# A change to a kernel

A Trainium2 kernel in Tile. Each change is traced through the code before it is run; then its result is given, and at the end why.

## The inputs

From the reference program:

~~~python
D_MODEL = 1024
BATCH = 1
SEQ = 256
DEPTH = 2
MIX_WIDTH = D_MODEL
GM_HEADS = 4
GM_WIDTH = MIX_WIDTH // 2
GM_HEAD_DIM = GM_WIDTH // GM_HEADS
GM_CHUNK = 128
GLA_HEADS = 4
GLA_WIDTH = MIX_WIDTH - GM_WIDTH
GLA_DV = GLA_WIDTH // GLA_HEADS
GLA_KEY_WIDTH = GLA_WIDTH // 2
GLA_DK = GLA_KEY_WIDTH // GLA_HEADS
GLA_GATE_RANK = 16
GLA_TAU = 16.0
GLA_CHUNK = 64
IN_COLS = 2 * GM_WIDTH + 2 * GLA_KEY_WIDTH + 2 * GLA_WIDTH + GLA_GATE_RANK
D_FF = 2816
N_EXPERTS = 8
TOP_K = 2
D_FF_EXPERT = 3584
N_DENSE = (DEPTH + 1) // 2
N_MOE = DEPTH // 2
LN_EPS = 1e-5
RMS_EPS = 1e-6
DEEPNORM_ALPHA = (2 * DEPTH) ** 0.25
DEEPNORM_BETA = (8 * DEPTH) ** -0.25
kernel_name = 'hybrid_gmlp_gla_deepnorm_moe'
_drawn_inputs = setup_inputs
def setup_inputs(seed: int = 0) -> dict:
    key = jax.random.key(seed)
    ks = jax.random.split(key, 22)
    nrm = jax.random.normal
    f32 = jnp.float32
    D = D_MODEL
    return {
        'x': nrm(ks[0], (BATCH, SEQ, D), f32),
        'w_in': nrm(ks[1], (DEPTH, D, IN_COLS), f32) * D ** -0.5,
        'gm_ws': nrm(ks[2], (DEPTH, GM_HEADS, GM_CHUNK, GM_CHUNK), f32) * GM_CHUNK ** -0.5,
        'gm_bs': 1.0 + 0.1 * nrm(ks[3], (DEPTH, GM_HEADS, GM_CHUNK), f32),
        'gm_ln_g': 1.0 + 0.1 * nrm(ks[4], (DEPTH, GM_WIDTH), f32),
        'gm_ln_b': 0.02 * nrm(ks[5], (DEPTH, GM_WIDTH), f32),
        'gla_wa2': nrm(ks[6], (DEPTH, GLA_GATE_RANK, GLA_KEY_WIDTH), f32) * GLA_GATE_RANK ** -0.5,
        'gla_ba': 0.1 * nrm(ks[7], (DEPTH, GLA_KEY_WIDTH), f32),
        'gla_norm_g': 1.0 + 0.1 * nrm(ks[8], (DEPTH, GLA_WIDTH), f32),
        'w_out': nrm(ks[9], (DEPTH, MIX_WIDTH, D), f32) * MIX_WIDTH ** -0.5 * DEEPNORM_BETA,
        'ln_mix_g': 1.0 + 0.1 * nrm(ks[10], (DEPTH, D), f32),
        'ln_mix_b': 0.02 * nrm(ks[11], (DEPTH, D), f32),
        'ffn_w_gate': nrm(ks[12], (N_DENSE, D, D_FF), f32) * D ** -0.5,
        'ffn_w_up': nrm(ks[13], (N_DENSE, D, D_FF), f32) * D ** -0.5,
        'ffn_w_down': nrm(ks[14], (N_DENSE, D_FF, D), f32) * D_FF ** -0.5 * DEEPNORM_BETA,
        'router_w': nrm(ks[15], (N_MOE, D, N_EXPERTS), f32) * D ** -0.5,
        'exp_w_gate': nrm(ks[16], (N_MOE, N_EXPERTS, D, D_FF_EXPERT), f32) * D ** -0.5,
        'exp_w_up': nrm(ks[17], (N_MOE, N_EXPERTS, D, D_FF_EXPERT), f32) * D ** -0.5,
        'exp_w_down': nrm(ks[18], (N_MOE, N_EXPERTS, D_FF_EXPERT, D), f32) * D_FF_EXPERT ** -0.5 * DEEPNORM_BETA,
        'ln_ffn_g': 1.0 + 0.1 * nrm(ks[19], (DEPTH, D), f32),
        'ln_ffn_b': 0.02 * nrm(ks[20], (DEPTH, D), f32),
    }
def setup_inputs(seed=0):
    import zlib
    import numpy as np
    out = dict(_drawn_inputs(seed))
    spreads = {}
    factors = {'gm_ln_b': 8.0, 'gla_ba': 5.099}
    for name, (base, spread) in spreads.items():
        noise = np.random.default_rng([zlib.crc32(name.encode()), seed]).standard_normal(out[name].shape)
        drawn = base * np.exp(spread * noise) if base else spread * noise
        out[name] = __import__('jax').numpy.asarray(drawn.astype(out[name].dtype))
    for name, factor in factors.items():
        out[name] = (out[name] * factor).astype(out[name].dtype)
    return out
~~~

## The kernel

This version passes the check below. Parts that the changes do not touch are left out, as marked.

~~~python
from contextlib import ExitStack
import concourse.bass as bass
import concourse.tile as tile
from concourse import mybir
from concourse.masks import make_identity
from concourse._compat import with_exitstack
F32 = mybir.dt.float32
F32R = mybir.dt.float32r
I32 = mybir.dt.int32
AF = mybir.ActivationFunctionType
ALU = mybir.AluOpType
AX = mybir.AxisListType
P = 128
D = 1024
KT = D // P
DEPTH = 2
H = 4
FF = 2816
FE = 3584
NE = 8
ALPHA = float((2 * DEPTH) ** 0.25)
LN_EPS = 1e-5
RMS_EPS = 1e-6
TAU = 16.0
NS = 15
NR = 6
NC = 3
NQ = 5
LEAD = 18
LEAD_E = 8
@with_exitstack
def trunk(ctx: ExitStack, tc: tile.TileContext, x, w_in, gm_ws, gm_bs, gm_ln_g, gm_ln_b, gla_wa2, gla_ba,
          gla_norm_g, w_out, ln_mix_g, ln_mix_b, ffn_g, ffn_u, ffn_d, router_w, exp_g, exp_u, exp_d,
          ln_ffn_g, ln_ffn_b, out):
    nc = tc.nc
    x = x[0]
    out = out[0]
    const = ctx.enter_context(tc.tile_pool(name="const", bufs=1))
    wt = ctx.enter_context(tc.tile_pool(name="wt", bufs=1))
    act = ctx.enter_context(tc.tile_pool(name="act", bufs=2))
    ps_y = ctx.enter_context(tc.tile_pool(name="psy", bufs=4, space=bass.MemoryType.PSUM))
    ps_w = ctx.enter_context(tc.tile_pool(name="psw", bufs=4, space=bass.MemoryType.PSUM))
    def f4(name, dt=F32, shape=(P, D)):
        return act.tile(list(shape), dt, tag="f4", name=name, bufs=2)
    def s2(name, dt=F32, shape=(P, 512)):
        return act.tile(list(shape), dt, tag="s2", name=name, bufs=13)
    def s1(name, dt=F32, shape=(P, 256)):
        return act.tile(list(shape), dt, tag="s1", name=name, bufs=8)
    def tiny(name, n, dt=F32):
        return act.tile([P, n], dt, tag="tiny", name=name, bufs=16, padded_shape=[P, 32])
    def psy(name, shape=(P, 512), dt=F32):
        return ps_y.tile(list(shape), dt, tag="y", name=name)
    def psw(name, shape=(P, 512), dt=F32):
        return ps_w.tile(list(shape), dt, tag="w", name=name)
    ctx.enter_context(tc.manual_schedule())
    xf = [f4(f"xin{tb}") for tb in range(2)]
    nc.sync.dma_start(xf[0], x[0:P, :])
    warm = const.tile([P, 1], F32, name="warm")
    nc.vector.memset(warm, 0.0)
    nc.scalar.activation(warm, warm, AF.Gelu)
    ident = const.tile([P, P], F32, name="ident")
    make_identity(nc, ident)
    tri = const.tile([P, P], F32, name="tri")
    nc.gpsimd.memset(tri, 1.0 / TAU)
    nc.gpsimd.affine_select(tri, tri, pattern=[[1, P]], compare_op=ALU.is_ge, fill=0.0, base=0,
                            channel_multiplier=-1)
    nc.gpsimd.memset(tri[0:64, 64:128], 0.0)
    suf = const.tile([P, P], F32, name="suf")
    nc.gpsimd.memset(suf, 1.0 / TAU)
    nc.gpsimd.affine_select(suf, suf, pattern=[[-1, P]], compare_op=ALU.is_ge, fill=0.0, base=-1,
                            channel_multiplier=1)
    nc.gpsimd.memset(suf[64:128, 0:64], 0.0)
    cmask = const.tile([P, 2], F32, name="cmask")
    nc.gpsimd.memset(cmask, 0.0)
    nc.gpsimd.memset(cmask[0:64, 0:1], 1.0)
    nc.gpsimd.memset(cmask[64:128, 1:2], 1.0)
    tri_r = const.tile([P, P], F32R, name="tri_r")
    nc.vector.tensor_copy(tri_r, tri)
    suf_r = const.tile([P, P], F32R, name="suf_r")
    nc.vector.tensor_copy(suf_r, suf)
    cind_r = const.tile([P, 2], F32R, name="cind_r")
    nc.vector.tensor_scalar(cind_r, cmask, 1.0 / TAU, None, op0=ALU.mult)
    mask_i = tri.bitcast(I32)
    mhalf = const.tile([P, 4], F32, name="mhalf")
    nc.gpsimd.memset(mhalf, -0.5)
    qbd = []
    scT = []
    for tb in range(2):
        t = const.tile([P, 2, 2, P], F32, name=f"qbd{tb}")
        nc.gpsimd.memset(t, 0.0)
        qbd.append(t)
        t = const.tile([P, H, P], F32, name=f"scT{tb}")
        nc.gpsimd.memset(t, 0.0)
        scT.append(t)
    idle = list(range(NS))
    class Stream:
        def __init__(self):
            self.plan, self.index, self.parts, self.raw, self.held = [], {}, {}, {}, {}
            self.loaded = self.split = self.freed = 0
            self.hold = False
            self.now = self.at = 0
            self.lead, self.reserve = LEAD, NR
        def add(self, key, src, a, b, pieces=1, ticks=4):
            self.index[key] = len(self.plan)
            self.plan.append((src, a, b, pieces, self.at))
            self.at += ticks
        def cols(self, key, w, c0, n, pieces=(1, 1), ticks=None):
            v = w[:, c0:c0 + n].rearrange("(k p) n -> p k n", p=P)
            kk = 2048 // n
            for u in range(KT // kk):
                self.add((*key, u), v[:, u * kk:u * kk + kk, :], kk, n, pieces[u], ticks or kk)
        def rows(self, key, w, r0, ticks=4):
            self.add(key, w[r0:r0 + 256, :].rearrange("(k p) n -> p k n", p=P), 2, D, 1, ticks)
        def slot(self, name, dt, a, b):
            n = idle.pop(0)
            t = wt.tile([P, 2048], dt, tag=f"w{n}", name=name)
            return t[:, 0:a * b].rearrange("p (a b) -> p a b", a=a), n
        def load(self):
            i = self.loaded
            src, a, b, pieces, _ = self.plan[i]
            self.raw[i] = r, _ = self.slot(f"r{i}", F32, a, b)
            n = a // pieces
            for q in range(0, a, n):
                nc.sync.dma_start(r[:, q:q + n, :], src[:, q:q + n, :])
            self.loaded += 1
        def convert(self):
            for _ in self.converting():
                pass
        def converting(self):
            i = self.split
            src, a, b, pieces, _ = self.plan[i]
            if i == self.loaded:
                self.load()
            r, slot = self.raw.pop(i)
            h, sh = self.slot(f"h{i}", F32R, a, b)
            l, sl = self.slot(f"l{i}", F32R, a, b)
            n = a // pieces
            for q in range(0, a, n):
                split(h[:, q:q + n, :], l[:, q:q + n, :], r[:, q:q + n, :])
                yield
            idle.append(slot)
            self.parts[i] = h, l
            self.held[i] = sh, sl
            self.split += 1
        def pump(self, most=100, lead=None):
            lead = lead or self.lead
            while True:
                while self.loaded < len(self.plan) and (
                        len(idle) > 1 + max(0, self.freed + self.reserve - self.split)):
                    self.load()
                if not most or self.split == len(self.plan) or len(idle) < 2:
                    break
                if self.plan[self.split][4] > self.now + lead:
                    break
                self.convert()
                most -= 1
        def get(self, key):
            i = self.index[key]
            while self.split <= i:
                self.convert()
            return self.parts[i]
        def free(self, key):
            assert self.index[key] == self.freed, (key, self.index[key], self.freed)
            self.parts.pop(self.freed)
            idle.extend(self.held.pop(self.freed))
            self.freed += 1
    W = Stream()
    class Task:
        def __init__(self, gen):
            self.gen, self.wait, self.over = gen, 0, False
            side.append(self)
            self.step()
        def step(self):
            try:
                self.wait = next(self.gen)
            except StopIteration:
                self.over = True
        def finish(self):
            while not self.over:
                self.step()
    side = []
    def tick(n=1):
        for _ in range(n):
            for t in list(side):
                if not t.over:
                    t.wait -= 1
                    if t.wait <= 0:
                        t.step()
            side[:] = [t for t in side if not t.over]
            W.now += 1
            W.pump(0 if W.hold else 100)
    def mm3(ps, xh, xl, wh, wl, start, stop):
        nc.tensor.matmul(ps, xh, wh, start=start, stop=False)
        nc.tensor.matmul(ps, xh, wl, start=False, stop=False)
        nc.tensor.matmul(ps, xl, wh, start=False, stop=stop)
    def split(dst_h, dst_l, src):
        nc.scalar.activation(dst_h, src, AF.Copy)
        nc.vector.tensor_tensor(dst_l, src, dst_h.bitcast(F32), op=ALU.subtract)
    def bcast(v, n):
        return v.rearrange("(o n) -> o n", o=1).broadcast_to([P, n])
    def load_gb(g, b, nm):
        r = []
        for v, n in ((g, "g"), (b, "b")):
            r.append([])
            for hf in range(2):
                t = s2(f"{n}{nm}{hf}")
                nc.gpsimd.dma_start(t, bcast(v[hf * 512:hf * 512 + 512], 512))
                r[-1].append(t)
        return r
    def rsqrt(dst, src, eps, n):
        nc.vector.tensor_scalar(dst, src, eps, None, op0=ALU.add)
        nc.gpsimd.tensor_tensor(dst, dst, mhalf[:, 0:n], op=ALU.pow)
    def norm(y, st, gt, bt, nm):
        mv = tiny(f"mv{nm}", 2)
        nc.vector.bn_aggr(mv, st)
        rs = tiny(f"rs{nm}", 1)
        rsqrt(rs, mv[:, 1:2], LN_EPS, 1)
        for hf in range(2):
            s = slice(hf * 512, hf * 512 + 512)
            nc.vector.scalar_tensor_tensor(y[:, s], y[:, s], mv[:, 0:1], gt[hf], op0=ALU.subtract, op1=ALU.mult)
            nc.vector.scalar_tensor_tensor(y[:, s], y[:, s], rs, bt[hf], op0=ALU.mult, op1=ALU.add)
    def to_T(tb, nm, xT):
        xh = act.tile([P, KT, P], F32R, tag="xh", name=f"xh{nm}{tb}")
        xl = act.tile([P, KT, P], F32R, tag="xl", name=f"xl{nm}{tb}")
        xT[tb] = xh, xl
        for hf in range(2):
            tp = psw(f"tp{nm}{tb}{hf}", (P, 4, P))
            for j in range(4):
                c = (hf * 4 + j) * P
                nc.tensor.transpose(tp[:, j, :], xf[tb][:, c:c + P], ident)
            split(xh[:, hf * 4:hf * 4 + 4, :], xl[:, hf * 4:hf * 4 + 4, :], tp)
            if hf == 0:
                yield 2
    def ln_T(py, tb, gb, nm, xT, lag, release):
        W.hold = True
        st = tiny(f"st{nm}{tb}", 12)
        for hf in range(2):
            s = slice(hf * 512, hf * 512 + 512)
# ... lines 239 to 248 left out
    def boundary(mm, py, gb, nm, xT, release=True):
        W.lead = 100
        mm(0)
        W.lead = LEAD
        t0 = Task(ln_T(py, 0, gb, nm, xT, 8, False))
        mm(1)
        t0.finish()
        return Task(ln_T(py, 1, gb, nm, xT, 10, release))
    def products(keys, xT, n, nm, done, ready=None, paired=False):
        if paired:
            for i, key in enumerate(keys):
                ps = [psw(f"{nm}{i}{tb}") for tb in range(2)]
                for u in range(2):
                    wh, wl = W.get((*key, u))
                    for tb in range(2):
                        xh, xl = xT[tb]
                        for j in range(4):
                            k = 4 * u + j
                            mm3(ps[tb], xh[:, k, :], xl[:, k, :], wh[:, j, :], wl[:, j, :], k == 0, k == KT - 1)
                            tick()
                        if u == 1:
                            done(i, tb, ps[tb])
                    W.free((*key, u))
            return
        for tb in range(2):
            if tb == 1 and ready is not None:
                ready.finish()
            for i, key in enumerate(keys):
                p = psw(f"{nm}{i}{tb}")
                kk = 2048 // n
                for u in range(KT // kk):
                    wh, wl = W.get((*key, u))
                    xh, xl = xT[tb]
                    for j in range(kk):
                        k = u * kk + j
                        mm3(p[:, 0:n], xh[:, k, :], xl[:, k, :], wh[:, j, :], wl[:, j, :], k == 0, k == KT - 1)
                        tick()
                    if tb == 1:
                        W.free((*key, u))
                done(i, tb, p)
    def transposed_parts(sg, nm, kt):
        tp = psw(f"th{nm}", (P, 4, P))
        for j in range(kt):
            nc.tensor.transpose(tp[:, j, :], sg[:, j * P:(j + 1) * P], ident)
        ch = act.tile([P, 4, P], F32R, tag="ch", name=f"ch{nm}", bufs=4)
        cl = act.tile([P, 4, P], F32R, tag="cl", name=f"cl{nm}", bufs=4)
        split(ch[:, 0:kt, :], cl[:, 0:kt, :], tp[:, 0:kt, :])
        return ch, cl
    def row_mm(py, key, ck, cl, first, last):
        wh, wl = W.get(key)
        for j in range(2):
            for hf in range(2):
                s = slice(hf * 512, hf * 512 + 512)
                mm3(py[hf], ck[:, j, :], cl[:, j, :], wh[:, j, s], wl[:, j, s], first and j == 0, last and j == 1)
            tick(2)
    wa_h, wa_l, wa2 = [], [], []
    stage = const.tile([P, P], F32, name="stage")
    nc.gpsimd.memset(stage, 0.0)
    cols = const.tile([P, H * DEPTH], F32, name="cols")
    def column_vectors():
        stp = psy("stp", (P, P))
        nc.tensor.transpose(stp, stage, ident)
        nc.vector.tensor_copy(cols, stp[:, 0:H * DEPTH])
    def bs_col(l, h):
        return cols[:, H * l + h:H * l + h + 1]
    def small_weights(l, queue, lag):
        t = s1(f"wa{l}", F32, (P, KT, 16))
        queue.dma_start(t, w_in[l, :, 2560:2576].rearrange("(k p) n -> p k n", p=P))
        t2 = const.tile([17, 256], F32, name=f"wa2_{l}")
        queue.dma_start(t2[0:16, :], gla_wa2[l])
        queue.dma_start(t2[16:17, :], gla_ba[l:l + 1, :])
        th = const.tile([P, KT, 16], F32R, name=f"wah{l}")
        tl = const.tile([P, KT, 16], F32R, name=f"wal{l}")
        yield lag
        split(th, tl, t)
        wa_h.append(th)
        wa_l.append(tl)
        wa2.append(t2)
    rw_h = const.tile([P, KT, NE], F32R, name="rw_h")
    rw_l = const.tile([P, KT, NE], F32R, name="rw_l")
    def router_weights():
        t = s1("rw", F32, (P, KT, NE))
        nc.gpsimd.dma_start(t, router_w[0].rearrange("(k p) n -> p k n", p=P))
        yield 40
        split(rw_h, rw_l, t)
    def mixer_plan(l):
        if l == 0:
            W.cols(("qk", l), w_in[l], 1024, 512, (4, 2), 8)
            W.cols(("v", l), w_in[l], 1536, 512, ticks=8)
        else:
            W.cols(("qk", l), w_in[l], 1024, 512)
            W.cols(("v", l), w_in[l], 1536, 512)
            W.at += 16
        W.cols(("gv", l), w_in[l], 512, 512)
        W.cols(("gu", l), w_in[l], 0, 512)
        W.at += 16
        W.cols(("og", l), w_in[l], 2048, 512)
        W.at += 8
        W.rows(("wo", l, 0), w_out[l], 0, 8)
        for u in range(1, 4):
            W.rows(("wo", l, u), w_out[l], u * 256)
        W.at += 12
    def mixer_small(l, queue):
        gmg = s2(f"gmg{l}")
        gmb = s2(f"gmb{l}")
        wsn = s2(f"wsn{l}", F32, (P, H, P))
        ngb = s2(f"ngb{l}")
        queue.dma_start(gmg, bcast(gm_ln_g[l], 512))
        queue.dma_start(gmb, bcast(gm_ln_b[l], 512))
        queue.dma_start(wsn, gm_ws[l].rearrange("h t s -> t h s"))
        queue.dma_start(ngb, bcast(gla_norm_g[l], 512))
        nc.gpsimd.affine_select(wsn, wsn, pattern=[[0, H], [-1, P]], compare_op=ALU.is_ge, fill=0.0, base=0,
                                channel_multiplier=1)
        return gmg, gmb, wsn, ngb
    def mixer(l, xT, small, ready, nxT):
        gmg, gmb, wsn, ngb = small
        wsT = s2(f"wsT{l}", F32, (P, H, P))
        pms = [None, None]
        cat = [[None, None], [None, None]]
        tasks = {}
        def gated(i, tb, p):
            if i == 0:
                tasks["gv", tb] = Task(gated_v(tb, p))
            else:
                tasks["gu", tb] = Task(gated_u(tb, p))
        def gated_v(tb, p):
            gv = s2(f"gv{l}{tb}")
            nc.scalar.activation(gv, p, AF.Gelu)
            st = tiny(f"gst{l}{tb}", 24)
            mv = tiny(f"gmv{l}{tb}", 8)
            rs = tiny(f"grs{l}{tb}", 4)
            for h in range(H):
                nc.vector.bn_stats(st[:, h * 6:h * 6 + 6], gv[:, h * P:(h + 1) * P])
# ... lines 382 to 407 left out
        def gated_u(tb, p):
            gu = s2(f"gu{l}{tb}")
            nc.scalar.activation(gu, p, AF.Gelu)
            yield 5
            tasks["gv", tb].finish()
            for h in range(H):
                s = slice(h * P, (h + 1) * P)
                nc.vector.scalar_tensor_tensor(gu[:, s], pms[tb][:, h, :], bs_col(l, h), gu[:, s],
                                               op0=ALU.add, op1=ALU.mult)
            yield 4
            cat[tb][0] = transposed_parts(gu, f"a{l}{tb}", 4)
# ... lines 419 to 421 left out
        def attend(i, tb, p):
            if i == 0:
                pqk[tb] = p
            else:
                vs[tb] = s2(f"v{l}{tb}")
                nc.scalar.activation(vs[tb], p, AF.Copy)
        def attention():
            yield 5 if l else 14
            z = psy(f"z{l}", (P, 2, 256))
            for tb in range(2):
# ... lines 432 to 436 left out
                pa = psy(f"pa{l}{tb}", (16, P))
                for k in range(KT):
                    mm3(pa, wa_h[l][:, k, :], wa_l[l][:, k, :], xh[:, k, :], xl[:, k, :], k == 0, k == KT - 1)
                aT = s1(f"aT{l}{tb}", F32, (17, P))
                nc.gpsimd.memset(aT, 1.0)
                nc.vector.tensor_copy(aT[0:16, :], pa)
                yield 5
                nc.tensor.matmul(z[:, tb, :], aT, wa2[l], start=True, stop=True)
            e = s2(f"e{l}", F32, (P, 2, 256))
            la = s2(f"la{l}", F32, (P, 2, 256))
            lh = s2(f"lh{l}", F32R, (P, 2, 256))
            ll = s2(f"ll{l}", F32R, (P, 2, 256))
            nc.scalar.activation(e, z, AF.Abs)
            nc.scalar.activation(e, e, AF.Exp, scale=-1.0)
# ... lines 451 to 456 left out
            for tb in range(2):
                pb = psy(f"pb{l}{tb}")
                for i, m in enumerate((tri_r, suf_r)):
                    o = pb[:, i * 256:i * 256 + 256]
                    nc.tensor.matmul(o, m, lh[:, tb, :], start=True, stop=False)
                    nc.tensor.matmul(o, m, ll[:, tb, :], start=False, stop=True)
                for p in range(2):
                    o = pd[:, tb, p * 2:p * 2 + 2]
                    nc.tensor.matmul(o, lh[:, tb, p * P:p * P + P], cind_r, start=True, stop=False)
                    nc.tensor.matmul(o, ll[:, tb, p * P:p * P + P], cind_r, start=False, stop=True)
                ebs = s2(f"ebs{l}{tb}")
                nc.scalar.activation(ebs, pb, AF.Exp)
                einv = s1(f"einv{l}{tb}")
                nc.scalar.activation(einv, pb[:, 0:256], AF.Exp, scale=-1.0)
                ebss.append(ebs)
                einvs.append(einv)
            dec = tiny(f"dec{l}", 8)
            nc.scalar.activation(dec, pd.rearrange("p a b -> p (a b)"), AF.Exp)
            yield 3
            qks, kdms, kTs = [], [], []
            for tb in range(2):
                ebs = ebss[tb]
                qk = s2(f"qkd{l}{tb}")
                nc.vector.scalar_tensor_tensor(qk[:, 0:256], pqk[tb][:, 0:256], 0.125, ebs[:, 0:256],
                                               op0=ALU.mult, op1=ALU.mult)
                nc.vector.tensor_tensor(qk[:, 256:512], pqk[tb][:, 256:512], einvs[tb], op=ALU.mult)
                kdm = s2(f"kdm{l}{tb}", F32, (P, 2, 256))
                for c in range(2):
                    if tb == 1 and c == 1:
# ... lines 486 to 490 left out
            for tb in range(2):
                yield 4
                pt = psy(f"qkT{l}{tb}")
                for j in range(4):
                    nc.tensor.transpose(pt[:, j * P:(j + 1) * P], qks[tb][:, j * P:(j + 1) * P], ident)
                kT = s1(f"kT{l}{tb}", F32, (P, 2, P))
                nc.scalar.activation(kT.rearrange("p a b -> p (a b)"), pt[:, 256:512], AF.Copy)
                for hh in range(2):
                    r = slice(64 * hh, 64 * hh + 64)
                    nc.scalar.activation(qbd[tb][r, :, hh, :], pt[r, 0:256].rearrange("p (a b) -> p a b", a=2),
                                         AF.Copy)
                kTs.append(kT)
            S = [None] * 4
            for c in range(3):
                tb = c // 2
                pk = psy(f"kv{l}{c}", (P, 2, 256))
                for p in range(2):
                    nc.tensor.matmul(pk[:, p, :], kdms[tb][:, c % 2, p * P:p * P + P],
                                     vs[tb][:, p * 256:p * 256 + 256], start=True, stop=True)
                s = s1(f"S{l}{c}", F32, (P, 2, P))
                for hh in range(2):
                    r = slice(64 * hh, 64 * hh + 64)
# ... lines 513 to 517 left out
                            nc.vector.scalar_tensor_tensor(s[r, p, :], S[c][r, p, :], dec[r, d:d + 1],
                                                           pk[r, p, hh * P:hh * P + P], op0=ALU.mult, op1=ALU.add)
                S[c + 1] = s
                yield 2
            for tb in range(2):
                psc = psy(f"sc{l}{tb}", (P, H, P))
                for p in range(2):
                    nc.tensor.matmul(psc[:, 2 * p:2 * p + 2, :], kTs[tb][:, p, :], qbd[tb][:, p, :, :],
                                     start=True, stop=True)
                nc.vector.copy_predicated(scT[tb], mask_i.unsqueeze(1).to_broadcast([P, H, P]), psc)
            for tb in range(2):
                yield 3
                po = psy(f"o{l}{tb}", (P, H, P))
                for h in range(H):
                    p, hh = divmod(h, 2)
                    for c in (2 * tb, 2 * tb + 1):
                        r = slice(64 * (c % 2), 64 * (c % 2) + 64)
                        nc.tensor.matmul(po[r, h, :], scT[tb][:, h, r], vs[tb][:, h * P:(h + 1) * P], start=True,
                                         stop=c == 0)
                        if c > 0:
                            nc.tensor.matmul(po[r, h, :], qbd[tb][:, p, hh, r], S[c][:, p, :], start=False, stop=True)
                sq = s2(f"sq{l}{tb}", F32, (P, H, P))
                nc.scalar.activation(sq, po, AF.Square)
                ms = tiny(f"ms{l}{tb}", 4)
                nc.vector.tensor_reduce(ms, sq, axis=AX.X, op=ALU.add)
                nc.vector.tensor_scalar(ms, ms, 1.0 / P, RMS_EPS, op0=ALU.mult, op1=ALU.add)
                nc.gpsimd.tensor_tensor(ms, ms, mhalf, op=ALU.pow)
                on = s2(f"on{l}{tb}", F32, (P, H, P))
                for h in range(H):
                    nc.vector.scalar_tensor_tensor(on[:, h, :], po[:, h, :], ms[:, h:h + 1],
                                                   ngb[:, h * P:(h + 1) * P], op0=ALU.mult, op1=ALU.mult)
                ons[tb] = on
        def out_gate(i, tb, p):
            tasks["og", tb] = Task(gate_o(tb, p))
        def gate_o(tb, p):
            sg = s2(f"sg{l}{tb}")
            nc.scalar.activation(sg, p, AF.Silu)
            tasks["att"].finish()
            nc.vector.tensor_tensor(sg, ons[tb].rearrange("p a b -> p (a b)"), sg, op=ALU.mult)
            yield 3
            cat[tb][1] = transposed_parts(sg, f"b{l}{tb}", 4)
        tasks["att"] = Task(attention())
        products([("qk", l), ("v", l)], xT, 512, f"qv{l}", attend, ready, l == 0)
        products([("gv", l), ("gu", l)], xT, 512, f"gm{l}", gated)
        products([("og", l)], xT, 512, f"og{l}", out_gate)
        gb = load_gb(ln_mix_g[l], ln_mix_b[l], f"mix{l}")
        py = [[psy(f"wo{l}{tb}{hf}") for hf in range(2)] for tb in range(2)]
        def out_mm(u, tb):
            tasks["gu", tb].finish()
            if u >= 2:
                tasks["og", tb].finish()
            ch, cl = cat[tb][u // 2]
            s = slice(2 * (u % 2), 2 * (u % 2) + 2)
            row_mm(py[tb], ("wo", l, u), ch[:, s, :], cl[:, s, :], u == 0, u == 3)
            if tb == 1:
                W.free(("wo", l, u))
        out_mm(0, 0)
        out_mm(0, 1)
        return boundary(lambda tb: [out_mm(u, tb) for u in (1, 2, 3)], py, gb, f"m{l}", nxT,
                        l + 1 < DEPTH)
    def hidden(pg, pu, nm, n):
        sg = s2(f"sg{nm}")
        nc.scalar.activation(sg[:, 0:n], pg[:, 0:n], AF.Silu)
        nc.vector.tensor_tensor(sg[:, 0:n], pu[:, 0:n], sg[:, 0:n], op=ALU.mult)
        return sg
    GROUPS = [(c, min(512, FF - c)) for c in range(0, FF, 512)]
    def ffn_plan():
        for g, (c0, n) in enumerate(GROUPS):
            W.cols(("fg", g), ffn_g[0], c0, n)
            W.cols(("fu", g), ffn_u[0], c0, n)
            W.at += 16
            if 0 < g < len(GROUPS) - 1:
                for u in range(2):
                    W.rows(("fd", 2 * g - 2 + u), ffn_d[0], ((g - 1) * 2 + u) * 256, 8)
        for u in range(FF // 256 - 3, FF // 256):
            W.rows(("fd", u), ffn_d[0], u * 256)
        W.at += 12
    def ffn(xT, ready, nxT, between):
        nu = FF // 256
        py = [[psy(f"fy{tb}{hf}") for hf in range(2)] for tb in range(2)]
        hT = {}
        def down(u, tb):
            if (u // 2, tb, 0) in hT:
                hT[u // 2, tb, 0].finish()
            ch, cl = hT[u // 2, tb]
            s = slice(2 * (u % 2), 2 * (u % 2) + 2)
            row_mm(py[tb], ("fd", u), ch[:, s, :], cl[:, s, :], u == 0, u == nu - 1)
            if tb == 1:
                W.free(("fd", u))
        for g, (c0, n) in enumerate(GROUPS):
            pgs = {}
            def finish(tb, pu, g=g, n=n):
                sg = hidden(pgs[tb], pu, f"f{g}{tb}", n)
                yield 4
                hT[g, tb] = transposed_parts(sg, f"f{g}{tb}", n // P)
            def done(i, tb, p):
                if i == 0:
                    pgs[tb] = p
                else:
                    hT[g, tb, 0] = Task(finish(tb, p))
            products([("fg", g), ("fu", g)], xT, n, f"f{g}", done, ready if g == 0 else None)
            if g in between:
                between[g]()
            if 0 < g < len(GROUPS) - 1:
                for u in (2 * g - 2, 2 * g - 1):
                    for tb in range(2):
                        down(u, tb)
        gb = load_gb(ln_ffn_g[0], ln_ffn_b[0], "ffn0")
        return boundary(lambda tb: [down(u, tb) for u in range(nu - 3, nu)], py, gb, "f", nxT)
    NG = FE // 512
    def moe_plan():
        for e in range(NE):
            for g in range(NG):
                W.cols(("eg", e, g), exp_g[0, e], g * 512, 512)
                W.cols(("eu", e, g), exp_u[0, e], g * 512, 512)
                if e + g == 0:
                    W.at += 16
                if e + g:
                    pe, pg = (e, g - 1) if g else (e - 1, NG - 1)
                    for u in range(2):
                        W.rows(("ed", pe, pg, u), exp_d[0, pe], (pg * 2 + u) * 256)
        for u in range(2):
            W.rows(("ed", NE - 1, NG - 1, u), exp_d[0, NE - 1], ((NG - 1) * 2 + u) * 256)
    def moe_constants():
        iota = const.tile([P, P], F32, name="iota")
        nc.gpsimd.iota(iota, pattern=[[1, P]], base=0, channel_multiplier=0, allow_small_or_imprecise_dtypes=True)
        pri = const.tile([P, NE], F32, name="pri")
        nc.gpsimd.iota(pri, pattern=[[-1, NE]], base=NE, channel_multiplier=0, allow_small_or_imprecise_dtypes=True)
        ut = const.tile([P, P], F32, name="ut")
        nc.gpsimd.memset(ut, 1.0)
        nc.gpsimd.affine_select(ut, ut, pattern=[[1, P]], compare_op=ALU.is_ge, fill=0.0, base=-1,
                                channel_multiplier=-1)
        ones = const.tile([P, P], F32, name="ones")
        nc.gpsimd.memset(ones, 1.0)
        ecst = const.tile([P, 2], F32, name="ecst")
        nc.gpsimd.memset(ecst, 2.718281828459045)
        return iota, pri, ut, ones, ecst
    def moe(xT, ready, consts):
        iota, pri, ut, ones, ecst = consts
        lg = const.tile([P, 2, NE], F32, name="lg")
        plt = psy("plt", (P, 2, NE))
        lTs = []
        def logits(tb):
            xh, xl = xT[tb]
            pl = psy(f"lg{tb}", (NE, P))
            for k in range(KT):
                mm3(pl, rw_h[:, k, :], rw_l[:, k, :], xh[:, k, :], xl[:, k, :], k == 0, k == KT - 1)
            lT = s1(f"lT{tb}", F32, (NE, P))
            nc.scalar.activation(lT, pl, AF.Copy)
            lTs.append(lT)
        def bc(t):
            return t.to_broadcast([P, 2, NE])
        pri_b = pri.unsqueeze(1).to_broadcast([P, 2, NE])
        def first_max(src, nm):
            m = const.tile([P, 2, 1], F32, name=f"m{nm}")
            nc.vector.tensor_reduce(m, src, axis=AX.X, op=ALU.max)
            q = const.tile([P, 2, NE], F32, name=f"q{nm}")
            nc.vector.tensor_tensor(q, src, bc(m), op=ALU.is_equal)
            nc.vector.tensor_tensor(q, q, pri_b, op=ALU.mult)
            r = const.tile([P, 2, 1], F32, name=f"r{nm}")
            nc.vector.tensor_reduce(r, q, axis=AX.X, op=ALU.max)
            nc.vector.tensor_tensor(q, q, bc(r), op=ALU.is_equal)
            return m, q
        sel = const.tile([P, 2, NE], F32, name="sel")
        rk = const.tile([P, 2, NE], F32, name="rk")
        gates = const.tile([P, 2, NE], F32, name="gates")
        cnt_i = const.tile([P, 1], I32, name="cnt_i")
        x2 = [[None, None], [None, None]]
        def parts_of_x(tb):
            for part in range(2):
                x2[tb][part] = [s2(f"x2{part}{tb}{hf}", F32R) for hf in range(2)]
            for hf in range(2):
                split(x2[tb][0][hf], x2[tb][1][hf], xf[tb][:, hf * 512:hf * 512 + 512])
        def routing():
            yield 2
            logits(0)
            yield 14
            ready.finish()
            parts_of_x(0)
            logits(1)
            parts_of_x(1)
            yield 2
            for tb in range(2):
                nc.tensor.transpose(plt[:, tb, :], lTs[tb], ident[0:NE, 0:NE])
            nc.vector.tensor_copy(lg, plt)
            m1, oh1 = first_max(lg, "1")
            lg2 = const.tile([P, 2, NE], F32, name="lg2")
            nc.vector.scalar_tensor_tensor(lg2, oh1, -3.0e38, lg, op0=ALU.mult, op1=ALU.add)
            m2, oh2 = first_max(lg2, "2")
            nc.vector.tensor_tensor(sel, oh1, oh2, op=ALU.add)
            W.pump(1, 100)
            yield 6
            pr = psy("pr", (P, 2, NE))
            nc.tensor.matmul(pr[:, 0, :], ut, sel[:, 0, :], start=True, stop=True)
            nc.tensor.matmul(pr[:, 1, :], ut, sel[:, 1, :], start=True, stop=False)
            nc.tensor.matmul(pr[:, 1, :], ones, sel[:, 0, :], start=False, stop=True)
            pc = psy("pc", (P, NE))
            for tb in range(2):
                nc.tensor.matmul(pc, ones, sel[:, tb, :], start=tb == 0, stop=tb == 1)
# ... lines 717 to 724 left out
            cnt = const.tile([P, 1], F32, name="cnt")
            nc.vector.tensor_reduce(cnt, pc, axis=AX.X, op=ALU.max)
            nc.vector.tensor_copy(cnt_i, cnt)
            w12 = const.tile([P, 2, 2], F32, name="w12")
            dl = const.tile([P, 2], F32, name="dl")
# ... lines 730 to 739 left out
        class Expert:
            def __init__(self, nm, rank, gate):
                self.nm, self.rank, self.gate = nm, rank, gate
                self.hT = {}
            def one_hot(self):
                nm = self.nm
                self.oh = act.tile([P, 2, P], F32R, tag="oh", name=f"oh{nm}")
                for tb in range(2):
                    nc.vector.tensor_scalar(self.oh[:, tb, :], iota, self.rank(tb), None, op0=ALU.is_equal)
            def pick(self, p, src):
                for j in range(4):
                    n = 0
                    for tb in range(2):
                        for part in range(2):
                            nc.tensor.matmul(p[:, j, :], src(tb, part, j), self.oh[:, tb, :], start=n == 0,
                                             stop=n == 3)
                            n += 1
            def gather_from_scratch(self):
                self.one_hot()
                yield 4
                yield from self.gather()
            def gather(self):
# ... lines 762 to 765 left out
                self.pt = act.tile([P, 2, P], F32R, tag="pt", name=f"pt{nm}")
                nc.scalar.activation(self.pt, tp, AF.Copy)
                xh = act.tile([P, KT, P], F32R, tag="xh", name=f"exh{nm}")
                xl = act.tile([P, KT, P], F32R, tag="xl", name=f"exl{nm}")
# ... lines 770 to 776 left out
            def product(self, units, nm):
                xh, xl = self.x
                p = psw(nm)
                for u, ((wh, wl), free) in enumerate(units):
                    for j in range(4):
                        k = 4 * u + j
                        mm3(p, xh[:, k, :], xl[:, k, :], wh[:, j, :], wl[:, j, :], k == 0, k == KT - 1)
                        tick()
                    free()
                return p
            def finish(self, g, pg, pu):
                sg = hidden(pg, pu, f"e{self.nm}{g}", 512)
                yield 13
                self.hT[g] = transposed_parts(sg, f"e{self.nm}{g}", 4)
# ... lines 791 to 803 left out
            def scatter(self):
                yp = []
                for hf in range(2):
                    yh = act.tile([P, 512], F32R, tag="ch", name=f"yh{self.nm}{hf}", bufs=4)
                    yl = act.tile([P, 512], F32R, tag="cl", name=f"yl{self.nm}{hf}", bufs=4)
# ... lines 809 to 821 left out
        def stream(keys):
            for key in keys:
                yield W.get(key), lambda: W.free(key)
        experts = [Expert(str(e), lambda tb, e=e: rk[:, tb, e:e + 1], lambda tb, e=e: gates[:, tb, e:e + 1])
                   for e in range(NE)]
        pgs = {}
        first = [None, None]
        tasks = {}
        def first_done(i, tb, p):
            if i == 0:
                pgs[tb] = p
                return
            sg = hidden(pgs[tb], p, f"e0_{tb}", 512)
            first[tb] = s2(f"sh{tb}", F32R), s2(f"sl{tb}", F32R)
            split(*first[tb], sg)
        W.reserve = NQ
# ... lines 838 to 842 left out
        def first_hidden():
            yield 4
            p = psw("gh", (P, 4, P))
            experts[0].pick(p, lambda tb, part, j: first[tb][part][:, j * P:(j + 1) * P])
            ch = act.tile([P, 4, P], F32R, tag="ch", name="che0f", bufs=4)
            cl = act.tile([P, 4, P], F32R, tag="cl", name="cle0f", bufs=4)
            split(ch, cl, p)
            experts[0].hT[0] = ch, cl
        prev = (experts[0], 0)
        hidden_tasks = {}
        for e, ex in enumerate(experts):
            for g in range(NG):
# ... lines 855 to 870 left out
                hidden_tasks[e, g] = task
                if g == NG - 3 and e + 1 < NE:
                    tasks["gather", e + 1] = Task(experts[e + 1].gather_from_scratch())
        px, pgr = prev
        hidden_tasks[NE - 1, NG - 1].finish()
        px.down(pgr, stream([("ed", int(px.nm), pgr, u) for u in range(2)]))
        Task(px.scatter()).finish()
        most = nc.values_load(cnt_i[0:1, 0:1], min_val=0, max_val=2 * P)
        with tc.If(most > P):
            num = const.tile([P, 1], F32, name="num")
            nc.vector.memset(num, 0.0)
            eid = const.tile([P, NE], F32, name="eid")
            nc.vector.tensor_scalar(eid, pri, -1.0, float(NE), op0=ALU.mult, op1=ALU.add)
            with tc.For_i(0, NE) as ei:
                mine = tiny("mine", NE)
                nc.vector.tensor_scalar(mine, eid, num, None, op0=ALU.is_equal)
                rg = tiny("rg", 4)
                for i, t in enumerate((rk, gates)):
                    for tb in range(2):
                        pick = tiny(f"pick{i}{tb}", NE)
                        nc.vector.tensor_tensor(pick, t[:, tb, :], mine, op=ALU.mult)
                        nc.vector.tensor_reduce(rg[:, i * 2 + tb:i * 2 + tb + 1], pick, axis=AX.X, op=ALU.add)
                nc.vector.tensor_scalar(rg[:, 0:2], rg[:, 0:2], float(-P), None, op0=ALU.add)
                nc.vector.tensor_scalar(num, num, 1.0, None, op0=ALU.add)
                def w(t):
                    return t[0, bass.ds(ei, 1)].rearrange("o a b -> (o a) b")
                def units(plan):
                    own = Stream()
                    plan(own)
                    for key in list(own.index):
                        yield own.get(key), lambda: own.free(key)
                def cols_of(t, g):
                    return units(lambda o: o.cols((), w(t), g * 512, 512))
                def rows_of(g):
                    return units(lambda o: [o.rows((u,), w(exp_d), (g * 2 + u) * 256) for u in range(2)])
                ex = Expert("z", lambda tb: rg[:, tb:tb + 1], lambda tb: rg[:, 2 + tb:3 + tb])
                Task(ex.gather_from_scratch()).finish()
# ... lines 908 to 919 left out
    W.load()
    wa = small_weights(0, nc.sync, 0)
    next(wa)
    W.load()
    for l in range(DEPTH):
        nc.sync.dma_start(stage[H * l:H * l + H, :], gm_bs[l])
    small = mixer_small(0, nc.sync)
# ... lines 927 to 939 left out
    W.convert()
    for _ in wa:
        pass
    W.pump()
# ... lines 944 to 946 left out
    def small_of_1():
        small.append(mixer_small(1, nc.gpsimd))
# ... lines 949 to 956 left out
    for tb in range(2):
        st = tiny(f"stz{tb}", 12)
        for hf in range(2):
            nc.vector.bn_stats(st[:, hf * 6:hf * 6 + 6], xf[tb][:, hf * 512:hf * 512 + 512])
# ... lines 961 to 964 left out
_INS = ['x', 'w_in', 'gm_ws', 'gm_bs', 'gm_ln_g', 'gm_ln_b', 'gla_wa2', 'gla_ba', 'gla_norm_g', 'w_out',
        'ln_mix_g', 'ln_mix_b', 'ffn_w_gate', 'ffn_w_up', 'ffn_w_down', 'router_w', 'exp_w_gate', 'exp_w_up',
        'exp_w_down', 'ln_ffn_g', 'ln_ffn_b']
def kernel(**inputs):
# ... lines 969 to 973 left out
    for name in _INS:
        a = np.ascontiguousarray(inputs[name])
        arrays[f"in_{name}"] = a
        args.append(nc.dram_tensor(f"in_{name}", a.shape, mybir.dt.from_np(a.dtype), kind="ExternalInput").ap())
    args.append(nc.dram_tensor("out_0", (1, 256, D), F32, kind="ExternalOutput").ap())
    with tile.TileContext(nc) as tc:
        trunk(tc, *args)
    r = run_bass_kernel_spmd(nc, [arrays], core_ids=[0])
    return r.results[0]["out_0"]
~~~

## The check

Each version is built for the chip and then run in the instruction-level simulator with its race detector on. The run must end, and the outputs must be finite and agree with the reference within bounds. A version can fail by a data race, a semaphore race, a deadlock, NaN or inf, wrong values, a read of memory that it has not written, or a refusal by the build. The simulator fills memory that was never written with NaN and refuses most reads of bytes that still belong to an earlier tile. Tile gives a tile its slot at its first write; tiles of one tag take their slots in the order in which the code first writes them, while other ready work may be reordered; a deadlock over slots is found when the kernel is built.

## Change 1, to the kernel above

~~~diff
--- before.py
+++ after.py
@@ -23,9 +23,13 @@
 RMS_EPS = 1e-6
 TAU = 16.0
 NS = 15
+NX = 2
 NR = 6
 NC = 3
 NQ = 5
+NB2 = 13
+NB1 = 7
+NBT = 15
 LEAD = 18
 LEAD_E = 8
 @with_exitstack
@@ -38,16 +42,18 @@
     const = ctx.enter_context(tc.tile_pool(name="const", bufs=1))
     wt = ctx.enter_context(tc.tile_pool(name="wt", bufs=1))
     act = ctx.enter_context(tc.tile_pool(name="act", bufs=2))
+    mix_only = ctx.enter_context(ExitStack())
+    mix = mix_only.enter_context(tc.tile_pool(name="mix", bufs=1))
     ps_y = ctx.enter_context(tc.tile_pool(name="psy", bufs=4, space=bass.MemoryType.PSUM))
     ps_w = ctx.enter_context(tc.tile_pool(name="psw", bufs=4, space=bass.MemoryType.PSUM))
     def f4(name, dt=F32, shape=(P, D)):
         return act.tile(list(shape), dt, tag="f4", name=name, bufs=2)
     def s2(name, dt=F32, shape=(P, 512)):
-        return act.tile(list(shape), dt, tag="s2", name=name, bufs=13)
+        return act.tile(list(shape), dt, tag="s2", name=name, bufs=NB2)
     def s1(name, dt=F32, shape=(P, 256)):
-        return act.tile(list(shape), dt, tag="s1", name=name, bufs=8)
+        return mix.tile(list(shape), dt, tag="s1", name=name, bufs=NB1)
     def tiny(name, n, dt=F32):
-        return act.tile([P, n], dt, tag="tiny", name=name, bufs=16, padded_shape=[P, 32])
+        return act.tile([P, n], dt, tag="tiny", name=name, bufs=NBT, padded_shape=[P, 32])
     def psy(name, shape=(P, 512), dt=F32):
         return ps_y.tile(list(shape), dt, tag="y", name=name)
     def psw(name, shape=(P, 512), dt=F32):
@@ -60,12 +66,12 @@
     nc.scalar.activation(warm, warm, AF.Gelu)
     ident = const.tile([P, P], F32, name="ident")
     make_identity(nc, ident)
-    tri = const.tile([P, P], F32, name="tri")
+    tri = s2("tri")[:, 0:P]
     nc.gpsimd.memset(tri, 1.0 / TAU)
     nc.gpsimd.affine_select(tri, tri, pattern=[[1, P]], compare_op=ALU.is_ge, fill=0.0, base=0,
                             channel_multiplier=-1)
     nc.gpsimd.memset(tri[0:64, 64:128], 0.0)
-    suf = const.tile([P, P], F32, name="suf")
+    suf = s2("suf")[:, 0:P]
     nc.gpsimd.memset(suf, 1.0 / TAU)
     nc.gpsimd.affine_select(suf, suf, pattern=[[-1, P]], compare_op=ALU.is_ge, fill=0.0, base=-1,
                             channel_multiplier=1)
@@ -74,25 +80,26 @@
     nc.gpsimd.memset(cmask, 0.0)
     nc.gpsimd.memset(cmask[0:64, 0:1], 1.0)
     nc.gpsimd.memset(cmask[64:128, 1:2], 1.0)
-    tri_r = const.tile([P, P], F32R, name="tri_r")
+    tri_r = mix.tile([P, P], F32R, name="tri_r")
     nc.vector.tensor_copy(tri_r, tri)
-    suf_r = const.tile([P, P], F32R, name="suf_r")
+    suf_r = mix.tile([P, P], F32R, name="suf_r")
     nc.vector.tensor_copy(suf_r, suf)
     cind_r = const.tile([P, 2], F32R, name="cind_r")
     nc.vector.tensor_scalar(cind_r, cmask, 1.0 / TAU, None, op0=ALU.mult)
-    mask_i = tri.bitcast(I32)
+    mask_i = tri_r.bitcast(I32)
     mhalf = const.tile([P, 4], F32, name="mhalf")
     nc.gpsimd.memset(mhalf, -0.5)
     qbd = []
     scT = []
     for tb in range(2):
-        t = const.tile([P, 2, 2, P], F32, name=f"qbd{tb}")
+        t = mix.tile([P, 2, 2, P], F32, name=f"qbd{tb}")
         nc.gpsimd.memset(t, 0.0)
         qbd.append(t)
-        t = const.tile([P, H, P], F32, name=f"scT{tb}")
+        t = mix.tile([P, H, P], F32, name=f"scT{tb}")
         nc.gpsimd.memset(t, 0.0)
         scT.append(t)
     idle = list(range(NS))
+    room = [wt] * NS
     class Stream:
         def __init__(self):
             self.plan, self.index, self.parts, self.raw, self.held = [], {}, {}, {}, {}
@@ -113,7 +120,7 @@
             self.add(key, w[r0:r0 + 256, :].rearrange("(k p) n -> p k n", p=P), 2, D, 1, ticks)
         def slot(self, name, dt, a, b):
             n = idle.pop(0)
-            t = wt.tile([P, 2048], dt, tag=f"w{n}", name=name)
+            t = room[n].tile([P, 2048], dt, tag=f"w{n}", name=name)
             return t[:, 0:a * b].rearrange("p (a b) -> p a b", a=a), n
         def load(self):
             i = self.loaded
@@ -312,13 +319,13 @@
     def bs_col(l, h):
         return cols[:, H * l + h:H * l + h + 1]
     def small_weights(l, queue, lag):
-        t = s1(f"wa{l}", F32, (P, KT, 16))
+        t = s2(f"wa{l}", F32, (P, KT, 16))
         queue.dma_start(t, w_in[l, :, 2560:2576].rearrange("(k p) n -> p k n", p=P))
-        t2 = const.tile([17, 256], F32, name=f"wa2_{l}")
+        t2 = mix.tile([17, 256], F32, tag="wa2", name=f"wa2_{l}")
         queue.dma_start(t2[0:16, :], gla_wa2[l])
         queue.dma_start(t2[16:17, :], gla_ba[l:l + 1, :])
-        th = const.tile([P, KT, 16], F32R, name=f"wah{l}")
-        tl = const.tile([P, KT, 16], F32R, name=f"wal{l}")
+        th = mix.tile([P, KT, 16], F32R, tag="wah", name=f"wah{l}")
+        tl = mix.tile([P, KT, 16], F32R, tag="wal", name=f"wal{l}")
         yield lag
         split(th, tl, t)
         wa_h.append(th)
@@ -327,7 +334,7 @@
     rw_h = const.tile([P, KT, NE], F32R, name="rw_h")
     rw_l = const.tile([P, KT, NE], F32R, name="rw_l")
     def router_weights():
-        t = s1("rw", F32, (P, KT, NE))
+        t = s2("rw", F32, (P, KT, NE))
         nc.gpsimd.dma_start(t, router_w[0].rearrange("(k p) n -> p k n", p=P))
         yield 40
         split(rw_h, rw_l, t)
@@ -560,6 +567,11 @@
         products([("qk", l), ("v", l)], xT, 512, f"qv{l}", attend, ready, l == 0)
         products([("gv", l), ("gu", l)], xT, 512, f"gm{l}", gated)
         products([("og", l)], xT, 512, f"og{l}", out_gate)
+        if l == DEPTH - 1:
+            mix_only.close()
+            more = ctx.enter_context(tc.tile_pool(name="more", bufs=1))
+            room.extend([more] * NX)
+            idle.extend(range(NS, NS + NX))
         gb = load_gb(ln_mix_g[l], ln_mix_b[l], f"mix{l}")
         py = [[psy(f"wo{l}{tb}{hf}") for hf in range(2)] for tb in range(2)]
         def out_mm(u, tb):
@@ -662,7 +674,7 @@
             pl = psy(f"lg{tb}", (NE, P))
             for k in range(KT):
                 mm3(pl, rw_h[:, k, :], rw_l[:, k, :], xh[:, k, :], xl[:, k, :], k == 0, k == KT - 1)
-            lT = s1(f"lT{tb}", F32, (NE, P))
+            lT = s2(f"lT{tb}", F32, (NE, P))
             nc.scalar.activation(lT, pl, AF.Copy)
             lTs.append(lT)
         def bc(t):
~~~

### Trace

1. Diff, in order.
   - Constants NX=2, NB2=13, NB1=7, NBT=15.
   - A nested `mix_only` stack with an SBUF pool `mix`. Tag "s2" stays at 13, "s1" moves from `act` to `mix` with 8→7, "tiny" goes 16→15.
   - `tri`, `suf` become slices of "s2" tiles; `tri_r`, `suf_r`, `qbd*`, `scT*` move to `mix`; `mask_i` becomes a view of `tri_r`.
   - `room` maps each weight slot to a pool, and `slot` uses `room[n]`.
   - `wa{l}` moves to "s2"; `wa2_{l}`, `wah{l}`, `wal{l}` become one-slot tags in `mix`; `rw` moves to "s2".
   - In mixer(1), after the `og` products, `mix` closes, `more` opens, and slots 15 and 16 are added.
   - `lT{tb}` moves to "s2".

2. Mask. Does `tri_r.bitcast(I32)` select the same elements? `tri` holds 1/16 or 0, with rows 0-63, columns 64-127 zeroed before `nc.vector.tensor_copy(tri_r, tri)`. 1/16 is a power of two, so narrowing the mantissa leaves it nonzero, and 0.0 has all bits zero. `copy_predicated` sees the same zero and nonzero pattern. The writer is the copy, ahead of any attention. Bitcasting an F32R tile already occurs in `split` (`dst_h.bitcast(F32)`). The mask is equivalent.

3. `tri` and `suf` as "s2" tiles. Last printed readers are the two `tensor_copy` lines, so both slots return at set-up. Early "s2" tiles: tri, suf, wa0, gmg, gmb, wsn, ngb, in total 7 of 13. Only columns 0:128 are written, and only those are read. No NaN is picked up.

4. Untagged `mix` tiles. With `bufs=1`, do `qbd0` and `qbd1`, both bound to variable `t`, share a slot and block? The earlier code made both in `const`, also `bufs=1`, from the same variable, and both must live together through `qbd[tb]`; names therefore separate them. `mix` is called the same way. Settled.

5. Space. Per partition, `mix` holds 7·1024 for "s1", 2·512 for tri_r and suf_r, 4·2048 for qbd and scT, 1024 for wa2, 2·512 for wah and wal: 7168+1024+8192+1024+1024 = 18432 bytes. `more` holds 2·8192 = 16384, inside the 18432 given back. The rest shrinks: one "s1" slot, one "tiny" slot, tri and suf, and one copy each of wa2, wah, wal. Nothing grows.

6. One-slot tags wa2, wah, wal. Layer 1's writes wait for layer 0's readers, the last of them `mm3(pa, wa_h[l]...)` and `nc.tensor.matmul(z..., aT, wa2[l])`, both in attention(0). Could small_weights(1) be written before those, making a cycle? Its call is in left-out lines. What is printed is that `small_of_1` is a hook of the kind the `between` argument of `ffn` takes, and ffn follows mixer(0), where `gate_o` runs `tasks["att"].finish()`. If the call sits there, the readers come first. The printed lines show no earlier call, so no fault follows.

7. Closing `mix`: is anything in it touched afterwards? The last readers are attention (tri_r, suf_r, mask_i, qbd, scT, wa, wa2, aT, einv, kT, S). `out_gate` for tb=0 creates `Task(gate_o)`, whose constructor steps it, and that first step runs `tasks["att"].finish()` before its first `yield`. So by the end of the og products attention(1) is wholly written. gated_u for tb=1 starts at the end of the gm products with `yield 5`; og gives 2 tb × 2 units × 4 = 16 ticks, so `tasks["gv", tb].finish()` runs at tick 5 and the task ends at tick 9. What remains is gate_o(1) after `yield 3`, which uses "ch", "cl" of `act` and a PSUM tile. All old accesses precede the new ones in program order.

8. New "s1" requests after the close? Printed callers are aT, einv, kT, S (attention only); wa, rw and lT, the callers outside it, all moved to "s2". No printed line after the close uses `s1`.

9. Slots 15 and 16. `room.extend([more] * NX)` gives 17 entries and `idle.extend(range(15, 17))` matches. The first write is a sync DMA or a `split`, into bytes attention(1) used. Tile's tracking orders it after the attention reads, which depend on no later DMA in the queue, so there is waiting but no cycle. In the overflow loop a new `Stream` pops from the same `idle` with all slots returned; indices stay inside `room`.

10. "s1" with 7. Attention: aT0 and aT1 end at z; einv0, einv1 end at qks; kT0, kT1 and three S tiles live together: 5. Even with both einv counted it is 7. It fits.

11. "s2" around routing, the tightest place. `products` for eg and eu takes 16 ticks per tb. routing: `yield 2`, lT0, `yield 14`, `ready.finish()`, four x2 tiles, lT1, four more x2: 10 live at tick 16. `done` for tb=0 follows that tick: sg0, sh0, sl0 make 13. Slots are exactly filled. `yield 2` then releases lT0 and lT1 through the transposes at tick 18. At tick 32 tb=1 holds 8 x2 + sh0 + sl0 + sg1 + sh1 + sl1 = 13 again, the peak that the passing kernel had. Does anything else hold a slot at tick 16? The mixer's ngb, wsT, vs, ons and gb have all their readers written by then. If routing starts a few ticks off, the lT tiles still end at its 18th tick, well before 32. The exact start lies in left-out lines 838 to 842; on the printed counts there is no deadlock.

12. "s2" elsewhere. rw lives 40 ticks, wa1 for its lag. During ffn the rest is small set 4, sg about 2, gb 4: 12 with rw and wa1. Inside attention those two would matter, but wa0 ends with the `for _ in wa` drain before the mixer. The place of the other two tasks is not printed.

13. "tiny" with 15. Mixer: gst, gmv, grs for two tb are 6, dec 1, ms 1-2, norm's st, mv, rs up to 6 at a boundary, when the mixer's are gone. In the loop mine, rg and four picks are 6, picks ending at once. 15 suffices.

14. Weighing. No fault is certain. The riskiest new access is the weight load into `more`, over bytes of `mix`; `tasks["att"].finish()` in the first step of `gate_o` closes it. Next comes the 13-of-13 count in routing, which holds. Residual doubt lies in left-out callers and in closing `mix` while PSUM pools entered later stay open, a different memory. The forecast is a pass.

Verdict before the run: it passes the check (chance of passing: 77 in 100).

### Result

The version passed the check.

## Why change 1 passed

A near version deadlocked:

~~~text
DeadlockException: Deadlock detected!
Tile sl1_3505 (needed by I-3507, InstTensorTensor from kernel.py::205) is waiting for a slot of tag 's2' of pool 'act' (bufs=12); all of that tag's slots are held by sge0_1_3501, sh0_3346, sh1_3504, sl0_3347, x2000_3300, x2001_3301, x2010_3335, x2011_3336, x2100_3302, x2101_3303, x2110_3337, x2111_3338.
Tile r81_3584 (needed by I-3585, InstDMACopy from kernel.py::131) is waiting for a slot of tag 'w9' of pool 'wt' (bufs=1); all of that tag's slots are held by r69_3130.
If the tiles on a line above must be live at the same time, raise bufs= for their tag or give some of them another tag.
  line 991, in kernel: with tile.TileContext(nc) as tc:
~~~

From that version to this one:

~~~diff
--- before.py
+++ after.py
@@ -23,10 +23,10 @@
 RMS_EPS = 1e-6
 TAU = 16.0
-NS = 16
+NS = 15
 NX = 2
 NR = 6
 NC = 3
 NQ = 5
-NB2 = 12
+NB2 = 13
 NB1 = 7
 NBT = 15
~~~

The tightest place is tag "s2" at the router. `parts_of_x` writes eight x2 tiles, read later, likely through `pick` in the gather (that call is not printed). `first_done` adds `sg`, `sh`, `sl` per half. When the second half is split, eight x2 tiles, sh0, sl0, sg, sh1 and sl1 must be live together: 13. `NB2 = 13` gives exactly that.

The near version had `NB2 = 12`. Its message lists those twelve holders (eight x2, sh0, sl0, sge0_1, sh1) and the thirteenth, sl1, waiting for a slot and needed by I-3507, the subtract in `split`. That subtract is itself a reader of sge0_1, so sge0_1 cannot be released until sl1 has a slot. The other holders are likely freed only by gather work written after it; part of that is not printed.

The second line of the message, r81 waiting for w9 held by r69, is likely a consequence: the conversion that would free r69 also needs Vector, behind the stuck subtract. `NS` 16 to 15 differs too, but the "s2" line explains the first wait alone; `NS` changed by itself is not run.

The deciding rule is in the message and the code: tiles of one tag that must live together need as many `bufs`. The passing kernel already had 13. Moving `lT0`, `lT1` into "s2" adds no lasting need, since the transposes into `plt` end them.

On a chip. No chip run of this version is shown, and a pass in the simulator leaves that open.

The trace in hindsight. The forecast was right. Step 11 decided it: "tb=1 holds 8 x2 + sh0 + sl0 + sg1 + sh1 + sl1 = 13", which is the near message's twelve holders plus the waiting sl1. The mix total of 18432 bytes against 16384 for `more`, the 16 ticks of og, and the "s1" upper bound of 7 (5 without the einv tiles, whose printed readers end before kT) recount the same. Step 6 (where `small_weights(1)` is called), step 11 (the start tick of routing) and step 12 (where the rw and wa1 tasks run) rested on left-out lines; the pass settles them for the simulator, along with closing `mix` while the PSUM pools stay open.

To carry over. When tiles are moved into a shared tag or its `bufs` is changed, count the tiles that must be live together at the tag's peak, including the output waiting for its slot while its input still holds one.
